# A change to a kernel

A Trainium2 kernel in raw Bass for eight cores. Each change is traced through the code before it is run; then its result is given, and at the end why.

## The inputs

From the reference program:

~~~python
D_MODEL = 1024
BATCH = 2
SEQ = 8192
DEPTH = 2
N_META = 16
CONV_WIDTH = 3
N_HEADS = 16
HEAD_DIM = 64
N_KV_HEADS = 4
Q_PER_KV = N_HEADS // N_KV_HEADS
WINDOW = 128
BLOCK = 128
ROPE_THETA = 10000.0
N_GROUPS = 4
EXPERTS_PER_GROUP = 8
N_EXPERTS = N_GROUPS * EXPERTS_PER_GROUP
TOP_K = 2
D_EXPERT = 256
N_A_LAYERS = DEPTH // 2
N_B_LAYERS = DEPTH - N_A_LAYERS
NORM_EPS = 1e-5
NEG_INF = -1e30
kernel_name = "yoco_shortconv_swa_sink_hier_moe"
def setup_inputs(seed: int = 0) -> dict:
    key = jax.random.key(seed)
    ks = jax.random.split(key, 21)
    D, F, E, G = D_MODEL, D_EXPERT, N_EXPERTS, N_GROUPS
    nrm = lambda k, s, sc: jax.random.normal(k, s, jnp.float32) * sc
    gain = lambda k, s: 1.0 + 0.02 * jax.random.normal(k, s, jnp.float32)
    return {
        "x": nrm(ks[0], (BATCH, SEQ, D), 1.0),
        "meta_tokens": nrm(ks[1], (N_META, D), 1.0),
        "conv_norm_g": gain(ks[2], (N_A_LAYERS, D)),
        "conv_w_in": nrm(ks[3], (N_A_LAYERS, D, 3 * D), D ** -0.5),
        "conv_w": nrm(ks[4], (N_A_LAYERS, CONV_WIDTH, D), CONV_WIDTH ** -0.5),
        "conv_w_out": nrm(ks[5], (N_A_LAYERS, D, D), D ** -0.5),
        "kv_norm_g": gain(ks[6], (D,)),
        "w_kv": nrm(ks[7], (D, 2 * N_KV_HEADS * HEAD_DIM), D ** -0.5),
        "attn_norm_g": gain(ks[8], (N_B_LAYERS, D)),
        "w_q": nrm(ks[9], (N_B_LAYERS, D, N_HEADS * HEAD_DIM), D ** -0.5),
        "w_o": nrm(ks[10], (N_B_LAYERS, N_HEADS * HEAD_DIM, D), (N_HEADS * HEAD_DIM) ** -0.5),
        "sinks": nrm(ks[11], (N_B_LAYERS, N_HEADS), 0.5),
        "ffn_norm_g": gain(ks[12], (DEPTH, D)),
        "router_group_w": nrm(ks[13], (DEPTH, D, G), D ** -0.5),
        "router_group_b": nrm(ks[14], (DEPTH, G), 0.01),
        "router_expert_w": nrm(ks[15], (DEPTH, D, E), D ** -0.5),
        "router_expert_b": nrm(ks[16], (DEPTH, E), 0.01),
        "w_gate": nrm(ks[17], (DEPTH, E, D, F), D ** -0.5),
        "w_up": nrm(ks[18], (DEPTH, E, D, F), D ** -0.5),
        "w_down": nrm(ks[19], (DEPTH, E, F, D), F ** -0.5),
        "final_norm_g": gain(ks[20], (D,)),
    }
~~~

## The kernel

This version passes the check below. Parts that the changes do not touch are left out, as marked.

~~~python
import numpy as np
from contextlib import ExitStack
import concourse.bass as bass
import concourse.mybir as mybir
from concourse.bass_utils import run_bass_kernel_spmd
F32 = mybir.dt.float32
BF16 = mybir.dt.bfloat16
ALU = mybir.AluOpType
AF = mybir.ActivationFunctionType
AX = mybir.AxisListType
I32 = mybir.dt.int32
U16 = mybir.dt.uint16
D = 1024
NCH = 8
# ... lines 15 to 21 left out
NE = 32
# ... lines 23 to 41 left out
NOV = [n_overflow(TT - 2), n_overflow(OWN)]
ALONE = 2
CONV_TILES = [(0, 130)] + [(HALO + TW * k, TW) for k in range(OWN // TW)]
# ... lines 45 to 51 left out
    def wait_ge(self, sem, n):
        n += self.start.get(sem.name, 0) if n > 0 else 0
        if n > self.seen.get(sem.name, 0):
            self.seen[sem.name] = n
            self.eng.wait_ge(sem, n)
SOFT = {"x", "win", "wout", "zero", "sc", "cp", "w", "xo", "wo", "yo", "wk", "wv", "ya", "yb", "cs", "tab", "wq", "woa", "fy"}
COPIED = [list(range(3, NE, 2)), list(range(NE))]
def build_program():
# ... lines 60 to 87 left out
    with ExitStack() as es:
        made, spare, start = {}, [], {}
        def S(name):
            if name not in made:
                fresh = name.rstrip("0123456789") in SOFT or not spare
                made[name] = es.enter_context(nc.semaphore(name)) if fresh else spare.pop()
            return made[name]
# ... lines 95 to 120 left out
        ps = es.enter_context(nc.psum_tensor("psb", [128, 4096], F32))
# ... lines 122 to 131 left out
        arena = sb(es, "arena", [128, 4, 6144], BF16)
        flat = arena[:, :, :].rearrange("p a b -> p (a b)")
# ... lines 134 to 152 left out
        SEQS = []
        for l in range(2):
            seq, done = [], 0
            for e in range(NE):
                seq.append(("m", e))
                late, of = e - ALONE + 2, NE - ALONE
                want = (late * NOV[l] + of - 1) // of if late > 0 else 0
                while done < min(want, NOV[l]):
                    seq.append(("o", done))
                    done += 1
            SEQS.append(seq)
# ... lines 164 to 185 left out
        def go(l, j):
            return j + NOV[0] * l
        nbar = [0]
        def barrier(waits, table=None):
# ... lines 190 to 195 left out
            if table is not None:
                overflow_dve(table)
# ... lines 198 to 202 left out
        def SS_pe(sq, bank, n, lo, hi):
            for c in range(lo, hi):
                mm = nc.tensor.matmul(ph(bank, 0, n), lhsT=onesb[:], rhs=sq[:, c, :n], start=(c == 0), stop=(c == NCH - 1))
            return mm
# ... lines 207 to 266 left out
        def dispatch_pe(l, d, i, B):
# ... lines 268 to 277 left out
            elif i == g["route"]:
# ... lines 279 to 281 left out
                for b in range(nb):
                    for c in range(NCH):
                        pe.wait_ge(S("x32"), 8 * D_ + c + 1)
                        mm = nc.tensor.matmul(ps[:, 3584 + 64 * b:3584 + 64 * b + 36], lhsT=B["x32"][:, c, 128 * b:128 * b + 128], rhs=B["wr"][:, c, :],
                                              start=(c == 0), stop=(c == NCH - 1))
                mm.then_inc(S("logits"), 1)
# ... lines 288 to 293 left out
            elif i == g["place"]:
# ... lines 295 to 301 left out
                for b in range(nb):
                    mm = nc.tensor.matmul(ps[:, base + 64:base + 96], lhsT=ones1[:], rhs=B["selb"][:, b, :], start=(b == 0), stop=(b == nb - 1))
                mm.then_inc(S("place"), 1)
        def rows_pe(l, d, b, B):
            pe.wait_ge(S("xnb"), 2 * tile_id(l, d) + 2)
            pv = ps[:, 3584:4096].bitcast(BF16)
            for c in range(NCH):
                mm = nc.tensor.transpose(out=pv[:, c * 128:(c + 1) * 128], in_=B["xnb"][:, c, 128 * b:128 * b + 128], identity=identb[:])
            mm.then_inc(S("rowsT"), 1)
# ... lines 311 to 371 left out
                V(nc.vector.scalar_tensor_tensor(out=T("den"), in0=T("dv"), scalar=1.0, in1=T("gsum"), op0=ALU.add, op1=ALU.mult))
                V(nc.vector.reciprocal(out=slotw[l][:, blk0:blk0 + nb, 0:1], in_=T("den")))
                nc.vector.tensor_tensor(out=slotw[l][:, blk0:blk0 + nb, 1:2], in0=slotw[l][:, blk0:blk0 + nb, 0:1], in1=T("dv"),
                                        op=ALU.mult).then_inc(S("slotw"), 1)
            elif i == g["send"]:
                dve.wait_ge(S("pick"), D_ + 1)
                V(nc.vector.tensor_reduce(out=B["sf"][:, 0:nb, :], in_=B["pick"][:, 0:nb, :, :], axis=AX.X, op=ALU.add))
                nc.vector.tensor_copy(out=slot[l][:, blk0:blk0 + nb, :], in_=B["sf"][:, 0:nb, :]).then_inc(S("slot"), 1)
        nrp = [0]
        def dispatch_pool(l, d, i, B):
            nb, D_ = TILES[l][d][1] // 128, tile_id(l, d)
            T = lambda k: B[k][:, 0:nb, :]
            row = lambda ap, w: ap.unsqueeze(1).to_broadcast([128, nb, w])
            def P(ins):
                nrp[0] += 1
                ins.then_inc(S("rp"), 1)
                pool.wait_ge(S("rp"), nrp[0])
            if i == STAGE[l]["slots"]:
                pool.wait_ge(S("cnt"), D_ + 1)
                pool.wait_ge(S("slot"), D_)
                P(nc.gpsimd.tensor_tensor(out=T("tt"), in0=T("pos"), in1=row(c_turn, 32), op=ALU.mult))
                P(nc.gpsimd.tensor_tensor(out=T("tt"), in0=T("tt"), in1=row(c_delta, 32), op=ALU.add))
                P(nc.gpsimd.tensor_scalar(out=T("val"), in0=T("pos"), scalar1=float(CAP), scalar2=None, op0=ALU.is_ge))
                P(nc.gpsimd.tensor_tensor(out=T("tt"), in0=T("tt"), in1=T("val"), op=ALU.mult))
                P(nc.gpsimd.tensor_tensor(out=T("tt"), in0=T("tt"), in1=T("pos"), op=ALU.add))
                P(nc.gpsimd.tensor_scalar(out=T("val"), in0=T("pos"), scalar1=128.0, scalar2=None, op0=ALU.is_ge))
                P(nc.gpsimd.tensor_tensor(out=T("val"), in0=T("val"), in1=row(c_rest, 32), op=ALU.mult))
                P(nc.gpsimd.tensor_tensor(out=T("tt"), in0=T("tt"), in1=T("val"), op=ALU.add))
                P(nc.gpsimd.tensor_tensor(out=T("val"), in0=T("tt"), in1=row(c_base, 32), op=ALU.add))
                nc.gpsimd.tensor_tensor(out=B["pick"][:, 0:nb, :, :], in0=B["sel"][:, 0:nb, :, :],
                                        in1=T("val").unsqueeze(2).to_broadcast([128, nb, 2, 32]), op=ALU.mult).then_inc(S("pick"), 1)
            if i != STAGE[l]["send"]:
                return
            for b in range(nb):
                bb = blk_id(l, d) + b
                q = bb % 2
                pool.wait_ge(S("slot"), tile_id(l, d) + 1)
                pool.wait_ge(S("xr"), bb + 1)
                if l == 0 and bb == 0:
                    pool.wait_ge(S("zero"), 16)
                for k in range(2):
                    scatter(xs[:], slot[l][:, blk_of(l, d) + b, k:k + 1], B["xr"][q][:].bitcast(U16), NSLOT - 1).then_inc(S("sc%d" % q), 16)
        def overflow_dve(l):
            J = NOV[l]
            room = arena[:, 3, :].bitcast(F32)
            le, lc = room[:, 800:800 + 32 * J], room[:, 800 + 32 * J:800 + 64 * J]
            O, at = {}, 512
            for k, n in (("nov", 32), ("cum", 32), ("ej", J), ("cp", J), ("bj", J), ("cn", J), ("ri", J), ("iv", J)):
                O[k] = room[:, at:at + n]
                at += n
            O["g"] = room[:, 0:512].rearrange("p (e x) -> p e x", e=32)
            le = le.rearrange("p (j x) -> p j x", j=J)
            lc = lc.rearrange("p (j x) -> p j x", j=J)
            jr = c_j[:, 0:J]
            def V(ins):
                nrv[0] += 1
                ins.then_inc(S("rv"), 1)
                dve.wait_ge(S("rv"), nrv[0])
            jx = lambda ap: ap.unsqueeze(2).to_broadcast([128, J, 32])
            xj = lambda ap: ap.unsqueeze(1).to_broadcast([128, J, 32])
            V(nc.vector.tensor_tensor(out=O["g"], in0=cnt[l][:].unsqueeze(2).to_broadcast([128, 32, 16]),
                                      in1=c_thr.unsqueeze(1).to_broadcast([128, 32, 16]), op=ALU.is_gt))
            V(nc.vector.tensor_reduce(out=O["nov"], in_=O["g"], axis=AX.X, op=ALU.add))
            V(nc.vector.tensor_tensor_scan(out=O["cum"], data0=c_one32, data1=O["nov"], initial=0.0, op0=ALU.mult, op1=ALU.add))
            V(nc.vector.tensor_tensor(out=le, in0=xj(O["cum"]), in1=jx(jr), op=ALU.is_le))
            V(nc.vector.tensor_reduce(out=O["ej"], in_=le, axis=AX.X, op=ALU.add))
            V(nc.vector.tensor_tensor(out=lc, in0=le, in1=xj(O["cum"]), op=ALU.mult))
            V(nc.vector.tensor_reduce(out=O["cp"], in_=lc, axis=AX.X, op=ALU.max))
            V(nc.vector.tensor_tensor(out=O["bj"], in0=jr, in1=O["cp"], op=ALU.subtract))
            V(nc.vector.tensor_tensor(out=le, in0=xj(c_i32), in1=jx(O["ej"]), op=ALU.is_equal))
            V(nc.vector.tensor_tensor(out=lc, in0=le, in1=xj(cnt[l][:]), op=ALU.mult))
            V(nc.vector.tensor_reduce(out=O["cn"], in_=lc, axis=AX.X, op=ALU.add))
            V(nc.vector.tensor_scalar(out=O["ri"], in0=O["bj"], scalar1=128.0, scalar2=c_p, op0=ALU.mult, op1=ALU.add))
            V(nc.vector.scalar_tensor_tensor(out=O["iv"], in0=O["cn"], scalar=-float(CAP), in1=O["ri"], op0=ALU.add, op1=ALU.is_le))
            V(nc.vector.tensor_scalar(out=O["iv"], in0=O["iv"], scalar1=float(1 << 20), scalar2=float(32 * CAP), op0=ALU.mult, op1=ALU.add))
            V(nc.vector.scalar_tensor_tensor(out=O["iv"], in0=O["ej"], scalar=float(OVROWS), in1=O["iv"], op0=ALU.mult, op1=ALU.add))
            V(nc.vector.tensor_tensor(out=O["iv"], in0=O["iv"], in1=O["ri"], op=ALU.add))
            V(nc.vector.tensor_scalar(out=O["ri"], in0=O["ri"], scalar1=-2.0, scalar2=float(-15 * OVROWS - 1), op0=ALU.mult, op1=ALU.add))
            V(nc.vector.scalar_tensor_tensor(out=O["ri"], in0=O["ej"], scalar=16.0, in1=O["ri"], op0=ALU.is_ge, op1=ALU.mult))
            V(nc.vector.tensor_tensor(out=O["iv"], in0=O["iv"], in1=O["ri"], op=ALU.add))
# ... lines 452 to 459 stand in the diff
            nc.gpsimd.dma_start(out=wb_d[l][e * 128:(e + 1) * 128, :], in_=wcat_d[l][e * 128:(e + 1) * 128, :]).then_inc(S("cp%d%d" % (l, i % 4)), 16)
        def load_w(l, e):
            g = gm(l, e)
            nc.gpsimd.dma_start(out=arena[:, g % 3, :], in_=wcat_d[l][e * 128:(e + 1) * 128, :]).then_inc(S("w%d" % (g % 3)), 16)
        def load_copied(l, e):
            g, i = gm(l, e), COPIED[l].index(e)
            sp.wait_ge(S("cp%d%d" % (l, i % 4)), 16 * (i // 4 + 1))
            nc.sync.dma_start(out=arena[:, g % 3, :], in_=wb_d[l][e * 128:(e + 1) * 128, :]).then_inc(S("wc%d" % (g % 3)), 16)
        def weights_at(l, e):
            g = gm(l, e)
            mine = [x for x in range(g + 1) if x % 3 == g % 3 and (x % NE in COPIED[x // NE]) == (e in COPIED[l])]
            return "wc%d" % (g % 3) if e in COPIED[l] else "w%d" % (g % 3), 16 * len(mine)
        nc.gpsimd.dma_start(out=h[:, :, x_cols(0)], in_=xT3[:, :, x_cols(0)]).then_inc(S("x0"), 16)
        nc.gpsimd.dma_start(out=triu[:], in_=triu_d[:]).then_inc(S("triu"), 16)
        nc.sync.dma_start(out=gains[:], in_=gains_d[:]).then_inc(S("consts"), 16)
        nc.sync.dma_start(out=ident[:], in_=ident_d[:]).then_inc(S("consts"), 16)
        nc.sync.dma_start(out=cst[:], in_=cst_d[:]).then_inc(S("consts"), 16)
        dve.wait_ge(S("consts"), 48)
        nc.vector.tensor_copy(out=identb[:], in_=ident[:])
        nc.vector.memset(ones1[:], 1.0)
        nc.vector.memset(onesb[:], 1.0 / D)
        nc.vector.memset(epsb[:], EPS)
        nc.vector.memset(cnt[0][:], 0.0)
        nc.vector.memset(cnt[1][:], 0.0).then_inc(S("made"), 1)
        pe.wait_ge(S("triu"), 16)
        for e in (pe, act, dve):
            e.wait_ge(S("made"), 1)
            e.wait_ge(S("consts"), 48)
        def phase_conv():
            with ExitStack() as st:
                w_out = sb(st, "w_out", [128, NCH, D], BF16)
                cw = sb(st, "cw", [128, 8, 3], F32)
                zrow = sb(st, "zrow", [128, D], BF16)
                rstd = sb(st, "rstdA", [128, TW], F32)
                xn = [sb(st, "xnA%d" % i, [128, NCH, TW], BF16) for i in range(2)]
                gcs = [sb(st, "gcs%d" % i, [128, TW], F32) for i in range(2)]
                u = sb(st, "u", [128, NCH, TW + 2], F32)
                cv = [sb(st, "cv%d" % i, [128, TW], F32) for i in range(4)]
                gbs = [sb(st, "gbs%d" % i, [128, TW], F32) for i in range(4)]
                y = [sb(st, "y%d" % i, [128, NCH, TW], BF16) for i in range(2)]
                B = dispatch_buffers(st, 0, sb(st, "xn32", [128, NCH, TW], F32)[:, :, :])
                NS = 8 * NT0
                STEPS = 8 * NT0 + 7 + 13
                def wcol(j, c, part):
                    a = (j % 2) * 3072 + (c * 3 + part) * 128
                    return arena[:, j // 2, a:a + 128]
                def conv_sp():
                    nc.sync.dma_start(out=cw[:], in_=cw_d[:]).then_inc(S("cw"), 16)
                    nc.sync.dma_start(out=B["wr"][:], in_=wr_d[0].rearrange("(c p) f -> p c f", p=128)).then_inc(S("rw0"), 16)
                    nc.sync.dma_start(out=B["rb"][:], in_=rb_d[0]).then_inc(S("rw0"), 16)
                def conv_pool():
                    for j in range(8):
                        if j == 1:
                            nc.gpsimd.dma_start(out=h[:, :, x_cols(1)], in_=xT3[:, :, x_cols(1)]).then_inc(S("x1"), 16)
                        nc.gpsimd.dma_start(out=arena[:, j // 2, (j % 2) * 3072:(j % 2) * 3072 + 3072], in_=w_in_d[j]).then_inc(S("win%d" % j), 16)
                    nc.gpsimd.dma_start(out=h[:, :, x_cols(2)], in_=xT3[:, :, x_cols(2)]).then_inc(S("x2"), 16)
                    for c in range(NCH):
                        nc.gpsimd.dma_start(out=w_out[:, c, :], in_=w_out_d[c * 128:(c + 1) * 128, :]).then_inc(S("wout"), 16)
                    for ti in range(3, NT0):
                        nc.gpsimd.dma_start(out=h[:, :, x_cols(ti)], in_=xT3[:, :, x_cols(ti)]).then_inc(S("x%d" % ti), 16)
                    pool.wait_ge(S("zrow"), 1)
                    nc.gpsimd.dma_start(out=xs[0:32 * CAP, :].rearrange("(a p) d -> p a d", p=128),
                                        in_=zrow[:].bitcast(U16).unsqueeze(1).to_broadcast([128, 32 * CAP // 128, D])).then_inc(S("zero"), 16)
                    for k in range(STEPS):
                        for d in range(NT0):
                            dispatch_pool(0, d, k - 8 * (d + 1) - 7, B)
                        if k >= 12 and k % 4 == 0 and (k - 12) // 4 < len(COPIED[0]):
                            pool.wait_ge(S("jval"), min(k, NS))
                            copy_w(0, (k - 12) // 4)
                        if k == NS - 1:
                            for e in range(3):
                                pool.wait_ge(S("jval"), NS - 8 + 2 * e + 2)
                                load_w(0, e)
                def J_pe(s):
                    ti, j = s // 8, s % 8
                    n = CONV_TILES[ti][1]
                    bA, bB = 2 * (j % 2), 2 * (j % 2) + 1
                    pe.wait_ge(S("win%d" % j), 16)
                    pe.wait_ge(S("xnA"), 8 * ti + 8)
                    pe.wait_ge(S("gbs"), s - 1)
                    for part, (bank, half) in enumerate(((bA, 0), (bA, 1), (bB, 0))):
                        if part == 2:
                            pe.wait_ge(S("u"), s - 1)
                        for c in range(NCH):
                            mm = nc.tensor.matmul(ph(bank, half, n), lhsT=wcol(j, c, part), rhs=xn[ti % 2][:, c, :n],
                                                  start=(c == 0), stop=(c == NCH - 1))
                        if part:
                            mm.then_inc(S(("jgate", "jval")[part - 1]), 1)
                def WOUT_pe(d, o):
# ... lines 549 to 552 left out
                    for jo in (2 * o, 2 * o + 1):
                        for c in range(NCH):
                            mm = nc.tensor.matmul(ph(4 + o % 2, jo % 2, n), lhsT=w_out[:, c, jo * 128:(jo + 1) * 128], rhs=y[d % 2][:, c, :n],
                                                  start=(c == 0), stop=(c == NCH - 1))
                    mm.then_inc(S("wo"), 1)
                def SSA_pe(ti, half):
# ... lines 559 to 561 left out
                    mm = SS_pe(xn[ti % 2], 6, CONV_TILES[ti][1], 4 * half, 4 * half + 4)
                    if half:
                        mm.then_inc(S("ssA"), 1)
# ... lines 565 to 686 left out
                    dve.wait_ge(S("logits"), NT0)
                    dve.wait_ge(S("xnb"), 2 * NT0)
                    dve.wait_ge(S("uhalo"), NS)
                conv_sp()
                conv_pool()
                conv_pe()
                conv_act()
                conv_dve()
                barrier([("sc%d" % q, sc_count(q, NKB)) for q in range(2)], 0)
                retire(("jgate", "jval", "gcs", "gbs", "u", "uhalo", "tap0", "tap1", "tap2", "ymul", "xnA"), NS)
                retire(("wo", "hadd"), 4 * NT0)
                retire(("ssA", "lnA", "rsA"), NT0)
        def phase_moe(l):
            with ExitStack() as st:
                T2 = CAP - 128
                J = NOV[l]
                seq = SEQS[l]
                K = len(seq)
                G0 = len(SEQS[0]) * l
                wov = sb(st, "wov", [128, 6144], BF16)
                xo = [sb(st, "xo%d" % i, [128, D], BF16) for i in range(5)]
                xg = [sb(st, "xg%d" % i, [128, D], BF16) for i in range(3)]
                xh = [sb(st, "xh%d" % i, [128, D], BF16) for i in range(2)]
                xT = [sb(st, "xT%d" % i, [128, NCH, CAP], BF16) for i in range(5)]
                xU = [sb(st, "xU%d" % i, [128, NCH, 128], BF16) for i in range(3)]
                sil = [sb(st, "sil%d" % i, [128, 2, CAP], F32) for i in range(2)]
                hd = [sb(st, "hd%d" % i, [128, 2, CAP], BF16) for i in range(2)]
                ym = [sb(st, "ym%d" % i, [128, D], F32) for i in range(2)]
                yh = [sb(st, "yh%d" % i, [T2, D], F32) for i in range(2)]
                yo = [sb(st, "yo%d" % i, [128, D], F32) for i in range(2)]
                def w_of(kind, i):
                    if kind == "m":
                        return arena[:, gm(l, i) % 3, :]
                    return arena[:, 3, :] if go(l, i) % 2 == 0 else wov[:, :]
                def wait_weights(kind, i):
                    if kind == "m":
                        name, n = weights_at(l, i)
                        pe.wait_ge(S(name), n)
                    else:
                        pe.wait_ge(S("wo%d" % (go(l, i) % 2)), 16 * (go(l, i) // 2 + 1))
                def load_x(e):
                    g = gm(l, e)
                    if e % 4 == 0:
                        gh = e // 4 + 8 * l
                        sp.wait_ge(S("turn"), turn_id[("h", l, e // 4 - 2)] + 1 if e >= 8 else 0)
                        nc.sync.dma_start(out=xh[gh % 2][:].bitcast(U16), in_=xs[4096 + e * T2:4096 + e * T2 + 128, :]).then_inc(S("xh%d" % (gh % 2)), 16)
                    sp.wait_ge(S("turn"), turn_id[("m", l, e - 3)] + 1 if e >= 3 else 0)
                    nc.sync.dma_start(out=xg[g % 3][:].bitcast(U16), in_=xs[e * 128:(e + 1) * 128, :]).then_inc(S("xg%d" % (g % 3)), 16)
                def moe_sp():
                    for q in range(2):
                        sp.wait_ge(S("sc%d" % q), sc_count(q, NKB + 16 * l))
                    for e in range(3):
                        load_x(e)
                    for k in range(K):
                        for kk in (0, 1, 2, 3) if k == 0 else (k + 3,):
                            if kk < K and seq[kk][0] == "m" and seq[kk][1] + 3 < NE:
                                load_x(seq[kk][1] + 3)
                        kind, i = seq[k]
                        if kind == "m":
                            g = gm(l, i)
                            sp.wait_ge(S("ymc"), g + 1)
                            nc.sync.dma_start(out=ys[i * 128:(i + 1) * 128, :], in_=ym[g % 2][:].bitcast(I32)).then_inc(S("ym%d" % (g % 2)), 16)
                            if i + 3 < NE and i + 3 in COPIED[l]:
                                sp.wait_ge(S("down"), G0 + k + 1)
                                load_copied(l, i + 3)
                            sp.wait_ge(S("y67"), G0 + k + 1)
                            nc.sync.dma_start(out=ys[4096 + i * T2:4096 + (i + 1) * T2, :], in_=yh[g % 2][:].bitcast(I32)).then_inc(S("yh%d" % (g % 2)), 16)
                def load_xo(j):
                    g = go(l, j)
                    pool.wait_ge(S("turn"), turn_id[("o", l, j - 5)] + 1 if j >= 5 else 0)
                    gather(xo[g % 5][:].bitcast(U16), o_rx[l][:, j:j + 1], xs[:], NSLOT - 1).then_inc(S("xo%d" % (g % 5)), 16)
                def load_wo(j):
                    g = go(l, j)
                    pool.wait_ge(S("down"), unit_o[(l, j - 2)] + 1 if j >= 2 else 0)
                    if j == 0 and len(COPIED[l]) == NE:
                        for q in range(4):
                            pool.wait_ge(S("cp%d%d" % (l, q)), 16 * (NE // 4))
                    gather(w_of("o", j), o_rw[l][:, j:j + 1], (wb_d if len(COPIED[l]) == NE else wcat_d)[l][:], NE * 128 - 1).then_inc(S("wo%d" % (g % 2)), 16)
                def moe_pool():
# ... lines 766 to 779 stand in the diff
                                load_xo(seq[kk][1] + 5)
# ... lines 781 to 792 stand in the diff
                        pool.wait_ge(S("down"), max(unit_m[(0, 29)], unit_o[(0, NOV[0] - 1)]) + 1)
                        nc.gpsimd.dma_start(out=flat[:, 16384:18432], in_=wk_d[:]).then_inc(S("wk"), 16)
                        nc.gpsimd.dma_start(out=flat[:, 18432:20480], in_=wv_d[:]).then_inc(S("wv"), 16)
                def turn_pe(t, src):
                    n = turn_id[t]
                    if n >= 2:
                        name, v = turn_free[n - 2]
                        pe.wait_ge(S(name), v)
                    pv = ps[:, (n % 2) * 512:(n % 2) * 512 + 512].bitcast(BF16)
                    for c in range(NCH):
                        mm = nc.tensor.transpose(out=pv[:, c * 128:(c + 1) * 128], in_=src[:, c * 128:(c + 1) * 128], identity=identb[:])
                    mm.then_inc(S("turn"), 1)
                def XT_pe(k):
                    kind, i = seq[k]
                    if kind == "o":
                        g = go(l, i)
                        pe.wait_ge(S("xo%d" % (g % 5)), 16 * (g // 5 + 1))
                        turn_pe(("o", l, i), xo[g % 5])
                        return
                    if i % 4 == 0:
                        gh = i // 4 + 8 * l
                        pe.wait_ge(S("xh%d" % (gh % 2)), 16 * (gh // 2 + 1))
                        turn_pe(("h", l, i // 4), xh[gh % 2])
                    g = gm(l, i)
                    pe.wait_ge(S("xg%d" % (g % 3)), 16 * (g // 3 + 1))
                    turn_pe(("m", l, i), xg[g % 3])
                def x_of(kind, i):
                    return (xT[gm(l, i) % 5], CAP) if kind == "m" else (xU[go(l, i) % 3], 128)
                def GU_pe(k):
                    kind, i = seq[k]
                    G = G0 + k
                    x_, n = x_of(kind, i)
                    w_ = w_of(kind, i)
                    wait_weights(kind, i)
                    if kind == "m":
                        pe.wait_ge(*free_of(("h", l, i // 4)))
                    pe.wait_ge(*free_of((kind, l, i)))
                    pe.wait_ge(S("sil"), G)
                    for q in range(4):
                        bank, f = 2 + q // 2, q % 2
                        if q == 2:
                            pe.wait_ge(S("hd"), G)
                        for c in range(NCH):
                            col = (q // 2) * 2048 + c * 256 + f * 128
                            mm = nc.tensor.matmul(ps[:, bank * 512 + f * n:bank * 512 + (f + 1) * n], lhsT=w_[:, col:col + 128], rhs=x_[:, c, 0:n],
                                                  start=(c == 0), stop=(c == NCH - 1))
                        if f:
                            mm.then_inc(S(("gate", "up")[q // 2]), 1)
                def free_of(t):
                    name, v = turn_free[turn_id[t]]
                    return S(name), v
                def DN_pe(k):
                    kind, i = seq[k]
                    G = G0 + k
                    w_ = w_of(kind, i)
                    pe.wait_ge(S("hd"), G + 1)
                    parts = [(0, 128, 4), (128, CAP, 6)] if kind == "m" else [(0, 128, 6)]
                    for (a, b, bank) in parts:
                        if bank == 4:
                            pe.wait_ge(S("ymc"), gm(l, i))
                        else:
                            pe.wait_ge(S("y67"), G)
                        for f in range(2):
                            for half in range(2):
                                col = 4096 + f * 1024 + half * 512
                                mm = nc.tensor.matmul(ps[0:b - a, (bank + half) * 512:(bank + half + 1) * 512], lhsT=hd[G % 2][:, f, a:b],
                                                      rhs=w_[:, col:col + 512], start=(f == 0), stop=(f == 1))
                        mm.then_inc(S("down128" if bank == 4 else "down"), 1)
                def moe_pe():
                    XT_pe(0)
                    XT_pe(1)
                    GU_pe(0)
                    XT_pe(2)
                    for k in range(K):
                        if k + 1 < K:
                            GU_pe(k + 1)
                        if k + 3 < K:
                            XT_pe(k + 3)
                        DN_pe(k)
                def XT_act(k):
                    kind, i = seq[k]
                    if kind == "o":
                        return
                    n = turn_id[("m", l, i)]
                    act.wait_ge(S("turn"), n + 1)
                    act.wait_ge(S("up"), unit_m[(l, i - 5)] + 1 if i >= 5 else 0)
                    nc.scalar.activation(out=xT[gm(l, i) % 5][:, :, 0:128], in_=ps[:, (n % 2) * 512:(n % 2) * 512 + 512].bitcast(BF16).rearrange("p (c x) -> p c x", c=NCH),
                                         func=AF.Copy).then_inc(S("xt_act"), 1)
                def GU_act(k):
                    kind, i = seq[k]
                    G = G0 + k
                    n = CAP if kind == "m" else 128
                    act.wait_ge(S("gate"), G + 1)
                    act.wait_ge(S("hd"), G - 1)
                    nc.scalar.activation(out=sil[G % 2][:, :, 0:n], in_=ps[:, 1024:1024 + 2 * n].rearrange("p (f x) -> p f x", f=2),
                                         func=AF.Silu).then_inc(S("sil"), 1)
                def DN_act(k):
                    kind, i = seq[k]
                    G = G0 + k
                    act.wait_ge(S("down"), G + 1)
                    if kind == "m":
                        g = gm(l, i)
                        act.wait_ge(S("yh%d" % (g % 2)), 16 * (g // 2))
                        nc.scalar.activation(out=yh[g % 2][:], in_=ps[0:T2, 3072:4096], func=AF.Copy).then_inc(S("y67"), 1)
                    else:
                        g = go(l, i)
                        act.wait_ge(S("yo%d" % (g % 2)), 16 * (g // 2))
                        nc.scalar.activation(out=yo[g % 2][:], in_=ps[:, 3072:4096], func=AF.Copy).then_inc(S("y67"), 1)
                def moe_act():
                    XT_act(0)
                    XT_act(1)
                    GU_act(0)
                    XT_act(2)
                    for k in range(K):
                        if k + 1 < K:
                            GU_act(k + 1)
                        if k + 3 < K:
                            XT_act(k + 3)
                        DN_act(k)
                def XT_dve(k):
                    kind, i = seq[k]
                    if kind == "o":
                        n = turn_id[("o", l, i)]
                        dve.wait_ge(S("turn"), n + 1)
                        dve.wait_ge(S("up"), unit_o[(l, i - 3)] + 1 if i >= 3 else 0)
                        nc.vector.tensor_copy(out=xU[go(l, i) % 3][:], in_=ps[:, (n % 2) * 512:(n % 2) * 512 + 512].bitcast(BF16).rearrange("p (c x) -> p c x", c=NCH)
                                              ).then_inc(S("xt_dve"), 1)
                    elif i % 4 == 0:
                        n = turn_id[("h", l, i // 4)]
                        pv = ps[:, (n % 2) * 512:(n % 2) * 512 + 512].bitcast(BF16).rearrange("p (c x) -> p c x", c=NCH)
                        dve.wait_ge(S("turn"), n + 1)
                        for r in range(4):
                            dve.wait_ge(S("up"), unit_m[(l, i + r - 5)] + 1 if i + r >= 5 else 0)
                            nc.vector.tensor_copy(out=xT[gm(l, i + r) % 5][:, :, 128:CAP], in_=pv[:, :, 32 * r:32 * r + 32]).then_inc(S("xt_dve"), 1)
                def GU_dve(k):
                    kind, i = seq[k]
                    G = G0 + k
                    n = CAP if kind == "m" else 128
                    dve.wait_ge(S("up"), G + 1)
                    dve.wait_ge(S("sil"), G + 1)
                    dve.wait_ge(S("down"), G - 1)
                    nc.vector.tensor_tensor(out=hd[G % 2][:, :, 0:n], in0=ps[:, 1536:1536 + 2 * n].rearrange("p (f x) -> p f x", f=2),
                                            in1=sil[G % 2][:, :, 0:n], op=ALU.mult).then_inc(S("hd"), 1)
                def DN_dve(k):
                    kind, i = seq[k]
                    if kind == "m":
                        g = gm(l, i)
                        dve.wait_ge(S("down128"), g + 1)
# ... lines 941 to 946 stand in the diff
                    XT_dve(2)
                    for k in range(K):
                        if k + 1 < K:
                            GU_dve(k + 1)
                        if k + 3 < K:
                            XT_dve(k + 3)
                        DN_dve(k)
                moe_sp()
                moe_pool()
                moe_pe()
                moe_act()
                moe_dve()
                barrier(ys_landed(l))
        def ys_landed(l):
            nm, no = NE * (l + 1), NOV[0] + (NOV[1] if l else 0)
            return [("%s%d" % (w, p), 16 * ((n + 1 - p) // 2)) for w, n in (("ym", nm), ("yh", nm), ("yo", no)) for p in range(2)]
        def phase_stream():
            with ExitStack() as st:
                tiles = TILES[0]
                NT = len(tiles)
                R = 6
                wq3 = flat[:, 0:8192].rearrange("p (c d) -> p c d", c=NCH)
                wo3 = flat[:, 8192:16384].rearrange("p (c d) -> p c d", c=NCH)
                wk3 = flat[:, 16384:18432].rearrange("p (c d) -> p c d", c=NCH)
                wv3 = flat[:, 18432:20480].rearrange("p (c d) -> p c d", c=NCH)
                x32 = flat[:, 20480:24576].bitcast(F32).rearrange("p (c x) -> p c x", c=NCH)
                y1 = [sb(st, "y1_%d" % i, [128, D], F32) for i in range(2)]
                y2 = [sb(st, "y2_%d" % i, [128, D], F32) for i in range(2)]
                cs = [sb(st, "cs%d" % i, [128, 2, TW], BF16) for i in range(2)]
                kvalid = sb(st, "kvalid", [128, 3, NKB], F32)
                esc = sb(st, "esc", [128, 2], F32)
                mask = sb(st, "mask", [128, 256], BF16)
                tab = [sb(st, "tab%d" % i, [128, 1024], BF16) for i in range(2)]
                KA = sb(st, "KA", [128, R * 128], BF16)
                KB = sb(st, "KB", [128, R * 128], BF16)
                Vc = sb(st, "Vc", [128, 4, 4, 128], BF16)
                Vp = sb(st, "Vp", [128, 6, 4, 128], BF16)
                rstd = sb(st, "rstdK", [128, TW], F32)
                xk = sb(st, "xk", [128, NCH, TW], BF16)
                xq = sb(st, "xq", [128, NCH, TW], BF16)
                rp = [sb(st, "rp%d" % i, [128, TW], F32) for i in range(4)]
                QA = [sb(st, "QA%d" % i, [128, 4, TW], BF16) for i in range(2)]
                QB = [sb(st, "QB%d" % i, [128, 4, TW], BF16) for i in range(2)]
                OT = [sb(st, "OT%d" % i, [128, NCH, TW], BF16) for i in range(2)]
                PT = [sb(st, "PT%d" % i, [128, 1024], BF16) for i in range(3)]
                es32 = [x_[0:1, :, :].rearrange("p c x -> p (c x)").bitcast(F32) for x_ in (xk, xq)]
                rden = [sb(st, "rden%d" % i, [64, 512], F32) for i in range(2)]
                B = dispatch_buffers(st, 1, x32)
                STEPS = 8 * (NT - 1) + 34 + 11
                blks = [t0 + b0 for (t0, n) in tiles for b0 in range(0, n, 128)]
                NBK = len(blks)
                def ring(kb):
                    return (kb + 1) % R
                def blocks(ti):
                    return range(blk_of(0, ti), blk_of(0, ti) + tiles[ti][1] // 128)
                def k_rope(ti):
                    return 0 if ti == 0 else 1 + 5 * (ti - 1)
                def q_rope(ti, i):
                    return 2 + 5 * (ti - 1) + i
                def last_rope(ti):
                    return 0 if ti == 0 else q_rope(ti, 3)
                def tiles_at(k, off, lo=0):
                    t = (k - off) // 8
                    return [t] if (k - off) % 8 == 0 and lo <= t < NT else []
                def part_at(k, off, n, lo=1):
                    return [(t, k - off - 8 * t) for t in range(lo, NT) if 0 <= k - off - 8 * t < n]
                OUT = (28, 29, 32, 33)
                def unit(ti, ui):
                    return 8 * (ti - 1) + ui
                def gather_y(b):
                    if b >= NBK:
                        return
                    p = b % 2
                    pool.wait_ge(S("zt"), 2 * (b - 2) + 2)
                    gather(y1[p][:].bitcast(I32), slot[0][:, b, 0:1], ys[:], NSLOT - 1).then_inc(S("ya%d" % p), 16)
                    pool.wait_ge(S("zmix"), b - 1)
                    gather(y2[p][:].bitcast(I32), slot[0][:, b, 1:2], ys[:], NSLOT - 1).then_inc(S("yb%d" % p), 16)
                def load_cs(ti):
                    if ti >= NT:
                        return
# ... lines 1027 to 1124 left out
                def PROJ_pe(ti, w3, x_, col):
                    n = tiles[ti][1]
                    for half in range(2):
                        for c in range(NCH):
                            mm = nc.tensor.matmul(ph(4, half, n), lhsT=w3[:, c, col + half * 128:col + half * 128 + 128], rhs=x_[:, c, :n],
                                                  start=(c == 0), stop=(c == NCH - 1))
                    mm.then_inc(S("proj"), 1)
                def VPROJ_pe(ti):
# ... lines 1133 to 1135 left out
                    for b in blocks(ti):
                        bi = b - blk_of(0, ti)
                        for c in range(NCH):
                            mm = nc.tensor.matmul(ph(4, bi), lhsT=xk[:, c, 128 * bi:128 * bi + 128], rhs=wv3[:, c, :],
                                                  start=(c == 0), stop=(c == NCH - 1))
                    mm.then_inc(S("vproj"), 1)
                def SC_pe(ti, s):
# ... lines 1143 to 1149 left out
                    for n_, (K_, Q_) in enumerate(((KA, QA), (KB, QB))):
                        for m in range(2):
                            gs = slice(32 * (g0 + m), 32 * (g0 + m) + 32)
                            mm = nc.tensor.matmul(psum[m][:, :].rearrange("p (i x) -> p i x", i=4), lhsT=K_[gs, r * 128:r * 128 + 128],
                                                  rhs=Q_[q][gs, :, 128 * qb:128 * qb + 128], start=(n_ == 0), stop=(n_ == 1))
                    mm.then_inc(S("score"), 1)
                def PV_pe(ti, v):
                    V_ = unit(ti, v)
# ... lines 1158 to 1164 left out
                    for kbi, lhs in enumerate((Vp[:, (cur - 1) % 6, g, :], Vc[:, cur % 4, g, :])):
                        mm = nc.tensor.matmul(psum[bank][:, :], lhsT=lhs, rhs=PT[(2 * (V_ // 2) + kbi) % 3][:, (v % 2) * 512:(v % 2) * 512 + 512],
                                              start=(kbi == 0), stop=(kbi == 1))
                    mm.then_inc(S("pv"), 1)
                def OPROJ_pe(ti, o):
# ... lines 1170 to 1173 left out
                    for jo in (2 * o, 2 * o + 1):
                        for c in range(NCH):
                            mm = nc.tensor.matmul(ph(5, jo % 2, n), lhsT=wo3[:, c, jo * 128:(jo + 1) * 128], rhs=OT[ti % 2][:, c, :n],
                                                  start=(c == 0), stop=(c == NCH - 1))
                    mm.then_inc(S("oproj"), 1)
                def ZADD_pe(ti, b, hf):
# ... lines 1180 to 1182 left out
                    for c4 in range(4):
                        c = hf * 4 + c4
                        mm = nc.tensor.transpose(out=psum[6][:, c4 * 128:(c4 + 1) * 128], in_=y1[b % 2][:, c * 128:(c + 1) * 128], identity=ident[:])
                    mm.then_inc(S("zt"), 1)
# ... lines 1187 to 1229 left out
                def PV_act(ti, v):
                    V_ = unit(ti, v)
# ... lines 1232 to 1257 left out
                def stream_act():
# ... lines 1259 to 1263 left out
                    for k in range(STEPS):
# ... lines 1265 to 1274 left out
                        for ti in tiles_at(k, 7):
                            act.wait_ge(S("xh"), 2 * ti)
                            RS_act("K", ti, rstd, 6, tiles[ti][1])
# ... lines 1278 to 1284 left out
                        for ti in tiles_at(k, 5):
# ... lines 1286 to 1289 left out
                            SQ_act("K", xk, t0, n, 0, NCH)
# ... lines 1291 to 1372 left out
        def phase_final():
            with ExitStack() as st:
# ... lines 1375 to 1433 left out
                def final_pe():
                    for k in range(STEPS):
                        b = k - 2
                        if 0 <= b < NB:
                            pe.wait_ge(S("fmix"), b + 1)
                            pe.wait_ge(S("fadd"), 2 * (b - 3) + 2)
                            for c in range(NCH):
                                bank = 2 * (b % 3) + c // 4
                                mm = nc.tensor.transpose(out=ps[:, bank * 512 + (c % 4) * 128:bank * 512 + (c % 4) * 128 + 128],
                                                         in_=y1[b % AHEAD][:, c * 128:(c + 1) * 128], identity=ident[:])
                            mm.then_inc(S("fturn"), 1)
# ... lines 1445 to 1496 left out
def prep_shared(inp):
    f = lambda a: np.ascontiguousarray(a, dtype=np.float32)
    S = {}
# ... lines 1500 to 1540 left out
    down = e32 >= 16
    put("turn", np.where(down, -2.0, 0.0)[None])
    first = 32 * CAP + np.where(down, (e32 - 16) * OVROWS + OVROWS - 1 + CAP, e32 * OVROWS - CAP)
# ... lines 1544 to 1577 left out
    S = prep_shared(inp)
    in_maps = []
    for core in range(8):
# ... lines 1581 to 1588 left out
    for core in range(8):
# ... lines 1590 to 1592 left out
~~~

## The check

Each version is built for the chip and then run in the instruction-level simulator with its race detector on. The run must end, and the outputs must be finite and agree with the reference within bounds. A version can fail by a data race, a semaphore race, a deadlock, NaN or inf, wrong values, a read of memory that it has not written, or a refusal by the build. The simulator fills memory that was never written with NaN and refuses most reads of bytes that still belong to an earlier tile. The race detector takes semaphore waits and drains, with what follows from them, as order. Queue order serves between TensorE's matmuls and transposes, except in the row-tile case below; on another engine it does not order a compute instruction's write after an earlier compute instruction's read, whatever the distance. It also counts as data races, when nothing orders them, two engines on one PSUM bank and 32-partition quadrant, reads included; two matmuls from different row tiles of one tiling mode into one bank and quadrant; and two Pool instructions in which different Q7 cores both read or both write the same 16 partitions, the cores being counted from each operand's start partition. A wait on an engine's compute instruction covers its earlier compute instructions. Most reads of SBUF or PSUM bytes last written under another tensor's name are refused, padding included.

## Change 1, to the kernel above

~~~diff
--- before.py
+++ after.py
@@ -452,8 +452,8 @@
             V(nc.vector.tensor_copy(out=o_rx[l][:], in_=O["iv"]))
             V(nc.vector.tensor_scalar(out=O["ri"], in0=O["ej"], scalar1=128.0, scalar2=c_p, op0=ALU.mult, op1=ALU.add))
             nc.vector.tensor_copy(out=o_rw[l][:], in_=O["ri"]).then_inc(S("table"), 1)
-            dve.wait_ge(S("table"), 2 * l + 1)
-            nc.vector.memset(arena[:, 3, :], 0.0).then_inc(S("table"), 1)
+            dve.wait_ge(S("table"), 3 * l + 1)
+            nc.vector.memset(arena[:, 3, :].bitcast(F32), 0.0).then_inc(S("table"), 1)
         def copy_w(l, i):
             e = COPIED[l][i]
             pool.wait_ge(S("cp%d%d" % (l, i % 4)), 16 * (i // 4))
@@ -766,14 +766,16 @@
                     for q in range(2):
                         pool.wait_ge(S("sc%d" % q), sc_count(q, NKB + 16 * l))
                     for i in range(5):
-                        nc.gpsimd.memset(xo[i][:], 0.0)
-                    nc.gpsimd.memset(wov[:], 0.0).then_inc(S("cleared"), 1)
+                        mm = nc.gpsimd.memset(xo[i][:].bitcast(F32), 0.0)
+                    mm.then_inc(S("cleared"), 1)
                     pool.wait_ge(S("cleared"), l + 1)
-                    pool.wait_ge(S("table"), 2 * l + 2)
+                    pool.wait_ge(S("table"), 3 * l + 1)
                     for j in range(5):
                         load_xo(j)
                     for j in range(2):
+                        pool.wait_ge(S("table"), 3 * l + 2 + j)
                         load_wo(j)
+                    late = 0
                     for k in range(K):
                         for kk in (0, 1, 2, 3) if k == 0 else (k + 3,):
                             if kk < K and seq[kk][0] == "o" and seq[kk][1] + 5 < J:
@@ -781,12 +783,18 @@
                         kind, i = seq[k]
                         if kind == "m":
                             if i + 3 < NE and i + 3 not in COPIED[l]:
-                                pool.wait_ge(S("down"), G0 + k + 1)
-                                load_w(l, i + 3)
+                                if k + 1 < K and seq[k + 1][0] == "o" and seq[k + 1][1] + 2 < J:
+                                    late = i + 3
+                                else:
+                                    pool.wait_ge(S("down"), G0 + k + 1)
+                                    load_w(l, i + 3)
                         else:
                             g = go(l, i)
                             if i + 2 < J:
                                 load_wo(i + 2)
+                            if late:
+                                load_w(l, late)
+                                late = 0
                             pool.wait_ge(S("y67"), G0 + k + 1)
                             scatter(ys[:], o_rx[l][:, i:i + 1], yo[g % 2][:].bitcast(I32), NSLOT - 1).then_inc(S("yo%d" % (g % 2)), 16)
                     if l == 0:
@@ -941,6 +949,7 @@
                         dve.wait_ge(S("ym%d" % (g % 2)), 16 * (g // 2))
                         nc.vector.tensor_copy(out=ym[g % 2][:], in_=ps[:, 2048:3072]).then_inc(S("ymc"), 1)
                 def moe_dve():
+                    nc.vector.memset(wov[:].bitcast(F32), 0.0).then_inc(S("table"), 1)
                     XT_dve(0)
                     XT_dve(1)
                     GU_dve(0)
~~~

### Trace

1. Hunks, in diff order.
 - `overflow_dve`: the wait on `table` becomes `3 * l + 1`, and the clear of `arena[:, 3, :]` is issued as fp32.
 - `moe_pool` prologue: the five `xo` clears are issued as fp32, and the Pool clear of `wov` goes. `cleared` moves to the last `xo` clear. The gathers of `xo` start at `table` 3l+1, and the two first `load_wo` calls wait for 3l+2 and 3l+3.
 - `moe_pool` loop: a `load_w(l, i + 3)` whose next unit is an overflow unit is held in `late` and issued after `load_wo(i + 2)`.
 - `moe_dve`: a VectorE memset of `wov`, incrementing `table`.

2. Count `table`. Each layer has three increments, all on VectorE: after the `o_rw` copy, after the clear of arena slot 3, and after the clear of `wov`. Layer 0 gives 1, 2, 3 and layer 1 gives 4, 5, 6. The VectorE wait `3 * l + 1` is met at 1 and at 4, exactly by the `o_rw` increment. It comes before the arena clear, so the scratch views `room` in that slot are finished with. The counts are right.

3. Are the fp32 views legal? `arena[:, 3, :]` and `wov` have 6144 bf16 columns, which is 3072 fp32; `xo[i]` has 1024, which is 512. Zero has the same bytes in both dtypes. `overflow_dve` already takes `arena[:, 3, :].bitcast(F32)`. The operands are SBUF, on engines that can write it. Legal.

4. Does `cleared` still cover all five `xo` buffers? `mm` holds the fifth memset. Pool waits for l+1 before any gather, and a wait on an engine's compute instruction covers its earlier compute instructions. Each of the five is therefore zero before `load_xo(0..4)`. The gathers also read `o_rx[l]`, written by VectorE before the `o_rw` copy, so `table` ≥ 3l+1 covers that read.

5. Which buffer does each first `load_wo` write? `w_of("o", i)` returns `arena[:, 3, :] if go(l, i) % 2 == 0 else wov[:, :]`, with `return j + NOV[0] * l`. Layer 0: `go` is 0 and 1. j=0 writes arena slot 3 after `table` ≥ 2, its clear; j=1 writes `wov` after `table` ≥ 3, its clear. Layer 0 matches.

6. Layer 1: `go(1, 0) = NOV[0]`. If this is even, the order is the same as in layer 0, with values 5 and 6. If it is odd, j=0 writes `wov` having waited only for `table` ≥ 5, the arena clear, while the `wov` clear is increment 6. So the parity of `NOV[0]` decides.

7. The body of `n_overflow` is left out, so its size has to come from the printed shapes. `load_x` reads 128 rows for four experts at stride `T2`, and `XT_dve` splits them into 32-column pieces, so T2 = 32 and `CAP` = 160. Own tokens are 2·8192/8 = 2048. `CONV_TILES` begins with 130 columns, so TT = 2178 and TT−2 = 2176, 17 blocks. `TOP_K` 2 gives 4352 assignments.
 An expert with c > 160 rows needs ceil((c−160)/128) overflow blocks. At most 2176 rows per expert gives 16, matching the sixteen thresholds of `c_thr`.
 The worst case: two experts at 160+15·128+1 = 2081 rows take 32 blocks and 4162 assignments. The 190 left let a third expert (161 rows) take one more, 33 in all. Spreading wider lowers the count, as each new expert's first block costs 161 instead of 128. A safe tight bound is thus 33. The scratch layout admits it: 512+64+6·33 = 774 ≤ 800, and 800+64·33 = 2912 ≤ 3072. A looser even bound cannot be excluded from the printed lines.

8. With `NOV[0]` = 33, run the layer 1 prologue. Pool waits for `table` ≥ 4, issues five `load_xo`, waits for `table` ≥ 5, then calls `load_wo(0)`: g = 33, odd, so the destination is `wov`. VectorE's `nc.vector.memset(wov[:].bitcast(F32), 0.0)` stands after the barrier in `moe_dve` and raises `table` to 6.
 Does another wait order the two? `load_wo(0)` has 0 for `down`, and since `len(COPIED[1]) == NE` it waits for the `cp1q` semaphores, raised by weight-copy DMAs. `cleared` is Pool's own. The `sc` waits concern scatters. None comes from the `wov` memset. The wait for 6 stands after this gather, before `load_wo(1)`, which writes arena slot 3. Nothing orders the gather's write and the memset, so they race. If the memset lands late, it also zeroes loaded weights.

9. Correction to be considered: could the earlier code have had the same hole? There one Pool memset of `wov` was waited for through `cleared`, and `table` ≥ 2l+2 covered the arena, both before either `load_wo`. Parity did not matter there; the split waits make it matter.

10. The `late` path. It is only set when `seq[k + 1]` is an overflow unit with index+2 < J. The next trip takes the `else` branch, calls `load_wo(i + 2)`, whose wait `down` ≥ `unit_o[(l, i)] + 1` lies past unit k, and then issues the held load. Unit k's read of slot `gm % 3` is over by then, so the overwrite is ordered and no load is lost.

11. Can holding it deadlock? Expert i+3 is at unit k+4 or later, and its `GU_pe` follows `DN_pe(k + 1)`, the one `load_wo` waits for. A Pool `load_xo` met in between waits for the turn of unit k+4, issued by `XT_pe` before `DN_pe(k + 1)`. `GU_pe(k + 2)` needs only weights already requested. No cycle forms. Layer 1 loads every main unit's weights through SP (`load_copied`), so `late` is idle there.

12. Weighing: everything in layer 0 closes, as does the `late` reordering. The fault lies in layer 1, where fixed waits 3l+2+j assume j=0 is arena slot 3, while the slot follows `go`'s parity. With the likely `NOV[0]` = 33, the gather into `wov` and its VectorE clear are unordered on every schedule. The forecast is a data race; the remaining doubt is the unseen value of `NOV[0]`.

Verdict before the run: it fails with a data race (chance of passing: 19 in 100).

### Result

The version failed with a data race.

~~~text
RaceCondition: Single-core race (core 0)
WRITE(sb150_wov) without proper synchronization with prior op WRITE(sb150_wov) which is DVE instruction #1701, but this WRITE is only synchronized with DVE instructions through #1700. The current op is SDMA packets on SWDGE queue 0 (qPoolDynamic) engines 0,1,2,3,4,5,6,7,8,9,10,11,12,13,14,15 (#320 on engine 0).
Prior Instruction I-21106 : DVE Memset out=[dt.float32@sb150_wov_set:[[3072, 128], [1, 3072]]] mode=Const constant=0  update:S[table]++1
Current Instruction I-17072 :  PL DMACopy out=[dt.bfloat16@sb150_wov_set:[[6144, 128], [1, 6144]]] in=[dt.bfloat16@wb1_set:[[6144, 4096], [1, 6144]], dt.int32@sb20_o_rw1_set:[[31, 128], [1, 1]], R[Pool_val_4095_6440]] queue=qPoolDynamic mode=Copy oob_is_err=False cce_op=AluOpType.bypass single_packet=False ant_dge_precooked=False  update:S[wo1]+=16
~~~

## Trying a fix

Steps 6 to 8 found this fault. The current op is the layer 1 gather reading `wb1` and `o_rw1`, raising `wo1`, so `go(1, 0)` is odd. It is ordered through DVE #1700 only; the `wov` memset is #1701, the sixth `table` increment. Each wait must follow the destination's parity.

~~~diff
--- before.py
+++ after.py
@@ -774,5 +774,5 @@
                         load_xo(j)
                     for j in range(2):
-                        pool.wait_ge(S("table"), 3 * l + 2 + j)
+                        pool.wait_ge(S("table"), 3 * l + 2 + go(l, j) % 2)
                         load_wo(j)
                     late = 0
~~~

A gather into arena slot 3 now waits for 3l+2 and one into `wov` for 3l+3, whatever the parity. In layer 1 the first gather waits for 6, and the second's wait for 5 is already met. The memset of `wov` precedes every wait in `moe_dve`, so no cycle forms. Layer 0 keeps its values. The remaining risk is a second fault after this point in layer 1, or a left-out user of `table`; the traced orders speak against both. Chance of passing: 91 in 100.

The patched version passed the check.

The run confirms that a wait chosen by `go(l, j) % 2` closes the race, and that nothing else in this version fails the check; the patched version was not run on a chip. The patch cures the fault: each gather waits for the clear of its own buffer. In layer 1 the first gather gives up its start before the `wov` clear, which is the overlap that raced. The whole of the change stays, though no run tested the `late` hunk alone.

## Why change 1 failed

The rule that decides is the check's: outside TensorE's own matmuls and transposes, a write must be synchronised with the prior write to the same bytes. Before the change, Pool cleared `wov` itself and waited for `cleared` before both gathers, so parity did not matter. The Trainium skill's architecture overview calls unsynchronised concurrent access to one memory a real hazard, so a chip could also be harmed: a late memset would zero loaded expert weights (not run).

The trace in hindsight. The forecast was right, and step 8 decided it. Step 7 rested on the left-out `n_overflow` and offered 33 as a tight bound without excluding an even one. The result settles the parity: a race in layer 1's `wo1` gather needs `NOV[0]` odd. The printed 31 columns of `o_rw1` also agree with step 7's counting at 2048 tokens: two experts at 1953 rows take 30 blocks, and the 190 assignments left allow one more. The exact value 33 stays unprinted. Steps 10 and 11 agree with the run: the patched version keeps the `late` path and passes.

To carry over. When one combined wait is split into a wait per buffer, check in each layer that every use waits at least for the clear of the buffer it picks. Choosing the awaited value by the same index expression does this, and a wait that covers every buffer would too: here j and `go(l, j) % 2` agree in layer 0 and part in layer 1 when `NOV[0]` is odd.
